# A change to a kernel

A Trainium2 kernel in raw Bass. Each change is traced through the code before it is run; then its result is given, and at the end why.

## The inputs

From the reference program:

~~~python
D_MODEL = 1024
BATCH = 1
SEQ = 512
DEPTH = 1
GRID_W = 64
CTX_LEN = 256
MIX_WIDTH = D_MODEL
FOURIER_HEAD_DIM = 64
FOURIER_WIDTH = MIX_WIDTH // 4
FOURIER_HEADS = FOURIER_WIDTH // FOURIER_HEAD_DIM
SSD_WIDTH = MIX_WIDTH - FOURIER_WIDTH
SSD_HEAD_DIM = 64
SSD_HEADS = SSD_WIDTH // SSD_HEAD_DIM
SSD_GROUPS = 4
SSD_STATE = 128
GROUP_STATE = SSD_GROUPS * SSD_STATE
CONV_WIDTH = 3
CHUNK = 128
D_FF = 2816
N_MOD = 9
MACARON_WEIGHT = 0.5
EPS = 1e-6
CONV_DIM = GROUP_STATE + SSD_WIDTH + GROUP_STATE
PROJ_WIDTH = FOURIER_WIDTH + SSD_WIDTH + CONV_DIM + 2 * SSD_HEADS
DEPTH_2 = 2
HEAD_DIM = 64
BLOCK = 128
ROPE_THETA = 10000.0
FOX_HEADS = 8
DSA_HEADS = 8
IDX_HEADS = 4
IDX_DIM = 64
DSA_TOPK_MAX = 256
RET_HEADS = 8
SWA_Q_HEADS = 8
SWA_KV_HEADS = 2
SWA_WINDOW = 128
N_BRANCH = 4
BRANCH_WIDTH = 8 * HEAD_DIM
N_IN = sum(COL_SIZES)
_drawn_inputs = setup_inputs
def setup_inputs(seed=0):
    out = dict(first_inputs(seed))
    for name, value in second_inputs(seed + 1).items():
        if name != "x":
            out[name + "_2"] = value
    return out
def setup_inputs(seed=0):
    import zlib
    import numpy as np
    out = dict(_drawn_inputs(seed))
    spreads = {}
    factors = {'conv_b': 2.938,
     'd_skip': 3.075,
     'forget_bias_2': 40.416,
     'ret_norm_2': 6.945,
     'attn_sinks_2': 97.107,
     'ffn_norm_2': 3.054,
     'conv_b_2': 5.849,
     'final_norm_2': 21.71}
    for name, (base, spread) in spreads.items():
        noise = np.random.default_rng([zlib.crc32(name.encode()), seed]).standard_normal(out[name].shape)
        drawn = base * np.exp(spread * noise) if base else spread * noise
        out[name] = jnp.asarray(drawn.astype(out[name].dtype))
    for name, factor in factors.items():
        out[name] = (out[name] * factor).astype(out[name].dtype)
    return out
~~~

## The kernel

This version passes the check below. Parts that the changes do not touch are left out, as marked.

~~~python
from contextlib import ExitStack
import numpy as np
import concourse.bass as bass
from concourse import mybir
F32 = mybir.dt.float32
F32R = mybir.dt.float32r
ALU = mybir.AluOpType
ACT = mybir.ActivationFunctionType
AX = mybir.AxisListType
D = 1024
L = 512
LC = 256
FF = 2816
NH = 12
# ... lines 15 to 18 left out
QA, KA, VA, FA, QB, KB, VB, QI, KI, WI, QC, KC, VC, GC, QD, KD, VD, GT = (
    0, 512, 1024, 1536, 1544, 2056, 2120, 2184, 2440, 2504, 2508, 3020, 3532, 4044, 4556, 5068, 5196, 5324)
def plan():
    s = []
    def fm(key, pieces):
        s.append((key, tuple(pieces), 0, 8, sum(p[3] for p in pieces)))
    def cols(key, name, i, at, n):
        for c in range(0, n, 128):
            fm(key, [(name, i, at + c, 128)])
    def tm(key, pieces):
        n = sum(p[3] for p in pieces)
        if 8 * n <= CAP:
            s.append((key, tuple(pieces), 0, 8, n))
        else:
            s.append((key, tuple(pieces), 0, 4, n))
            s.append((key, tuple(pieces), 4, 4, n))
    def ffn(n, g_name, g_at, u_name, u_at, d_name, i):
        for g in range(2):
            for j in range(11 * g, 11 * g + 11):
                fm(n, [(g_name, i, g_at + 128 * j, 128)])
                fm(n, [(u_name, i, u_at + 128 * j, 128)])
            for m in range(8):
                s.append((n, ((d_name, i, 128 * m, 128),), 11 * g, 6, 128))
                s.append((n, ((d_name, i, 128 * m, 128),), 11 * g + 6, 5, 128))
    ffn("ffn1", "ffn1_w_gate", 0, "ffn1_w_up", 0, "ffn1_w_down", 0)
    ffn("ffn1c", "ffn1_w_gate", 0, "ffn1_w_up", 0, "ffn1_w_down", 0)
    tm("dt", [("w_in", 0, DT0, 24)])
    tm("uf", [("w_in", 0, 0, 256)])
    cols("z", "w_in", 0, Z0, 768)
    tm("cdt", [("w_in", 0, DT0, 24)])
    cols("cxb", "w_in", 0, XS0, 1280)
    cols("xbc", "w_in", 0, C0, 1792)
    cols("wo", "w_out", 0, 0, 1024)
    ffn("ffn2", "ffn2_w_gate", 0, "ffn2_w_up", 0, "ffn2_w_down", 0)
# ... lines 53 to 61 stand in the diff
        tm("vbwf", [(w2, l, VB, 64), (w2, l, WI, 4), (w2, l, FA, 8)])
        cols("qa", w2, l, QA, 512)
# ... lines 64 to 82 stand in the diff
    return s
def offsets(stream):
    at, where, out = 0, {}, []
    for _, pieces, k0, nk, nc_ in stream:
# ... lines 87 to 90 left out
        out.append(where[k])
    return out, at
PAR = [("ada_b", 72), ("n1pre", 8), ("n1post", 8), ("mpre", 8), ("mpost", 8), ("n2pre", 8), ("n2post", 8),
# ... lines 94 to 149 left out
class Eng:
# ... lines 151 to 157 left out
    def do(self, fn, after=(), inc=True):
        self.wait(after)
        if not inc:
            fn(self.e)
            return None
        self.n += 1
        fn(self.e).then_inc(self.sem, 1)
        return (self.sem, self.n)
    def now(self):
        return (self.sem, self.n)
# ... lines 168 to 186 left out
class Ring:
    def __init__(self, aps):
        self.slots, self.i = [Slot(a) for a in aps], 0
    def take(self):
        for _ in self.slots:
            s = self.slots[self.i % len(self.slots)]
            self.i += 1
            if not s.out:
# ... lines 195 to 209 stand in the diff
def program(nc, WS, AW, XT, CT, FW, PR, CN, OUT):
    STREAM = plan()
    OFF, _ = offsets(STREAM)
    ctx = ExitStack()
    names = [0]
    def sbuf(stack, shape, dt=F32):
        names[0] += 1
        return stack.enter_context(nc.sbuf_tensor(f"b{names[0]}", shape, dt))
    with ctx:
        def sem(n):
            return ctx.enter_context(nc.semaphore(n))
        P = Eng(nc.tensor, sem("s_pe"))
        A = Eng(nc.scalar, sem("s_act"))
        V = Eng(nc.vector, sem("s_dve"))
        G = Eng(nc.gpsimd, sem("s_pool"))
        S = Eng(nc.sync, sem("s_sp"))
# ... lines 226 to 230 left out
        def dma(eng, out, in_, after=()):
            k = didx[0] % ND
            didx[0] += 1
            eng.wait([after, (dsem[k], dcount[k])] if dcount[k] else after)
            dcount[k] += 16
            eng.e.dma_start(out, in_).then_inc(dsem[k], 16)
            return (dsem[k], dcount[k])
# ... lines 238 to 241 left out
        HH = sbuf(ctx, [128, 8, L], F32R)
        HL = sbuf(ctx, [128, 8, L], F32R)
        par = sbuf(ctx, [128, NPAR])
        mod = sbuf(ctx, [128, 72, 2])
        gn = sbuf(ctx, [128, 9, 8])
        cc = sbuf(ctx, [128, 8, 2])
        io = sbuf(ctx, [128, 256])
        idr = sbuf(ctx, [128, 12], F32R)
        ident, ones = io[:, 0:128], io[:, 128:256]
        eps = sbuf(ctx, [128, 1])
        T = Ring([sbuf(ctx, [128, 512]) for _ in range(5)])
        TB = Ring([sbuf(ctx, [128, 512]) for _ in range(5)])
        PSt = [ctx.enter_context(nc.psum_tensor(f"ps{i}", [128, 512], F32)) for i in range(8)]
        PS = Ring(PSt[0:6])
        PY = Ring(PSt[6:8])
        def pv(name, i=0, n=1):
            return par[:, PAT[name] + i:PAT[name] + i + n]
        st = {"dma": 0, "split": 0, "use": 0}
        raw_tok, raw_free, split_tok, split_free = {}, [[] for _ in range(NR)], {}, [[] for _ in range(NS)]
        def pump_dma(limit):
            while st["dma"] < min(limit, len(STREAM)):
                c = st["dma"]
                _, _, _, nk, n = STREAM[c]
                k = c % NR
                S.wait(raw_free[k])
# ... lines 267 to 270 left out
        def pump_split(limit):
            while st["split"] < min(limit, len(STREAM)):
                c = st["split"]
                _, _, _, nk, n = STREAM[c]
# ... lines 275 to 285 left out
        def next_w(key):
            c = st["use"]
            assert STREAM[c][0] == key, (STREAM[c][0], key)
            st["use"] += 1
            _, _, k0, nk, n = STREAM[c]
            w = W()
            w.n, w.nk, w.k, w.k0 = n, nk, c % NS, k0
            pump_split(c + NS)
            w.tok = split_tok[c]
            w.hi = whi[w.k][:, 0:nk * n].rearrange("p (t n) -> p t n", t=nk)
            w.lo = wlo[w.k][:, 0:nk * n].rearrange("p (t n) -> p t n", t=nk)
            return w
        def done_w(w, tok):
            split_free[w.k] = [tok]
        def barrier():
            t = [e.now() for e in (P, A, V, G) if e.n] + [(dsem[k], dcount[k]) for k in range(ND) if dcount[k]]
# ... lines 302 to 307 stand in the diff
                a = after(k)
                for n, (u, v) in enumerate(((0, 0), (0, 1), (1, 0))):
# ... lines 310 to 315 stand in the diff
            while k < nk:
                w = next_w(key)
                t = mm3(b[:, 0:N], b.free, lambda i: (w.hi[:, i - k, :], w.lo[:, i - k, :]), src,
                        list(range(k, k + w.nk)), lambda i: [w.tok, rdy[i]], k == 0, k + w.nk == nk)
                done_w(w, t)
                k += w.nk
            return b, t
        def lin_fm(key, count, src, rdy, N, evac, nk=8):
            for m in range(count):
                b, t = fm_tile(key, nk, src, rdy, N)
                evac(m, b, t)
                yield
        def lin_tm(key, count, src, rdy, nb, evac):
            for c in range(count):
                banks, k = [PS.take() for _ in range(nb)], 0
                while k < 8:
                    w = next_w(key)
                    for tb in range(nb):
                        b = banks[tb]
                        t = mm3(b[:, 0:w.n], b.free,
                                lambda i: tuple(x[:, 128 * tb:128 * tb + 128] for x in src(i)),
                                lambda i: (w.hi[:, i - k, :], w.lo[:, i - k, :]), list(range(k, k + w.nk)),
                                lambda i: [w.tok, rdy[i]], k == 0, k + w.nk == 8)
                        if tb == nb - 1:
                            done_w(w, t)
                        if k + w.nk == 8:
                            evac(c, tb, b, t)
                    k += w.nk
                yield
# ... lines 345 to 348 left out
        class Norm:
            def __init__(self, N, n=8):
                self.b, self.N, self.n, self.i, self.held = PY.take(), N, n, 0, None
            def add(self, tile, tok):
# ... lines 353 to 397 left out
        def addnorm(dst, dtoks, tiles, toks, N, gain, nr, out):
            r, t = nr.finish()
            for i in range(8):
# ... lines 401 to 408 left out
                yield
        def src_of(hi, lo, N):
            return lambda k: (hi[:, k, 0:N], lo[:, k, 0:N])
        hsrc = src_of(HH, HL, L)
        d0 = dma(A, par[:, :], PR)
        d1 = dma(A, io[:, :], CN[:, 0:256])
        d2 = dma(A, X[:, :, :], XT.rearrange("p (t n) -> p t n", t=8))
        c_tok = [d1]
        e_tok = V.do(lambda e: e.memset(eps[:, :], 1e-6))
        i_tok = V.do(lambda e: e.tensor_copy(idr[:, :], io[:, 0:12]), [d1])
        m_tok = []
# ... lines 420 to 447 stand in the diff
            if half is None:
                f = lambda e: e.scalar_tensor_tensor(gn[:, i, :], s, 1.0, pv(gname, 0, 8), ALU.add, ALU.mult)
            else:
                f = lambda e: e.scalar_tensor_tensor(gn[:, i, :], s, half, pv(gname, 0, 8), ALU.mult, ALU.mult)
            return V.do(f, [mt[idx], d0])
        def shift(idx, which):
            return lambda i: mod[:, 8 * idx + i, which:which + 1]
        def gain(i):
            return lambda t: gn[:, i, t:t + 1]
        def parg(name, at=0):
            return lambda t: pv(name, at + t)
        def ffn(key, ph, Y, ytok, src, rdy, N, conv=None, norm=None):
            hh = sbuf(ph, [128, 11, N], F32R)
            hl = sbuf(ph, [128, 11, N], F32R)
            for g in range(2):
                hr = []
                for j in range(11):
                    jj = 11 * g + j
                    bg, tg = fm_tile(key, 8, src, rdy, N)
# ... lines 467 to 475 left out
                    else:
                        def taps(bb, tt, o, f):
                            w0, w1, w2 = (pv("cw2", conv * 132 + 44 * r + f) for r in range(3))
                            a = A.do(lambda e: e.activation(o[:, 0:N], bb[:, 0:N], ACT.Identity,
                                                            bias=pv("cb2", conv * 44 + f), scale=w2), [tt, o.free])
# ... lines 481 to 524 left out
        def conv_silu(out, b, t, ch, N, after):
            w0, w1, w2 = (pv("conv_w", 14 * r + ch) for r in range(3))
# ... lines 527 to 536 left out
        def turn(dst, src, nb, after):
            b = PS.take()
            for i in range(nb):
                p = P.do(lambda e: e.transpose(b[:, 128 * i:128 * i + 128], src[:, 128 * i:128 * i + 128], ident),
                         [after, b.free if i == 0 else None, c_tok], inc=(i == nb - 1))
            a = A.do(lambda e: e.activation(dst, b[:, 0:128 * nb].rearrange("p (i n) -> p i n", i=nb), ACT.Copy), [p])
            b.free = [a]
            return a, p
        def upto(strip, j, lo, n, ofs=0):
            at = 385 + lo - 128 * j + ofs
            return strip[:, at:at + n]
        pump_dma(NR)
# ... lines 549 to 555 stand in the diff
            barrier()
        cstk = ExitStack()
        CX = sbuf(cstk, [128, 8, LC])
        HC = sbuf(cstk, [128, 8, LC], F32R)
        LW = sbuf(cstk, [128, 8, LC], F32R)
        dcx = dma(A, CX[:, :, :], CT.rearrange("p (t n) -> p t n", t=8))
        cx = tiles_of(CX)
        rdyc = []
        ystk = ExitStack()
        yx, ytx = sbuf(ystk, [128, 8, L]), [None] * 8
        with ExitStack() as ph:
            ring = Ring([sbuf(ph, [128, 1024]) for _ in range(2)])
# ... lines 568 to 575 stand in the diff
                v = gains(*a_)
            m_tok = [v]
            barrier()
        toks, rdy = [], []
        with ExitStack() as ph:
            yc, ytc = sbuf(ph, [128, 8, LC]), [None] * 8
            hold = {}
            def side():
                yield from addnorm(x, [d2] * 8, tiles_of(yx), ytx, L, gain(1), nx, toks)
                yield from prenorm(x, toks, L, gain(2), shift(3, 0), [P.now()], rdy, HH, HL)
                hold["n"] = Norm(LC)
# ... lines 587 to 593 stand in the diff
        ystk.close()
        mx = ExitStack()
        h0 = sbuf(mx, [128, 2, 4, 192])
# ... lines 597 to 611 left out
        with ExitStack() as ph:
# ... lines 613 to 621 left out
            with ExitStack() as p2:
# ... lines 623 to 711 left out
                rdyc = []
# ... lines 713 to 715 left out
                barrier()
# ... lines 717 to 762 left out
            barrier()
# ... lines 764 to 781 left out
        state, arfree, gt_, ztoks, ybs = {}, [[None, None], [None, None]], {}, [None] * 6, {}
# ... lines 783 to 814 left out
        def u1(h, i):
            hp, hf, hb = h % 2, h, 12 + h
            lo, hi = 128 * i, 128 * i + 128
# ... lines 818 to 827 left out
            if i < 3:
                al = A.do(lambda e: e.activation(q[:, hi:512], ar[:, hp, 0, hi:512], ACT.Exp,
                                                 bias=nacol[:, i, hf:hf + 1]), [art, act_, q.free])
# ... lines 831 to 833 left out
        def u2(h, i):
            hf, hb = h, 12 + h
            lo, hi = 128 * i, 128 * i + 128
# ... lines 837 to 866 left out
        units = [(h, i) for h in range(NH) for i in range(4)]
# ... lines 868 to 881 left out
        rdy = [None] * 8
# ... lines 883 to 914 left out
        barrier()
        mx.close()
        cstk.close()
        with ExitStack() as ph:
# ... lines 919 to 929 left out
            barrier()
        with ExitStack() as ph:
# ... lines 932 to 938 left out
            barrier()
        for l in range(2):
            with ExitStack() as ph:
# ... lines 942 to 944 left out
                MG = sbuf(ph, [128, 8, L])
                yf = sbuf(ph, [128, 4, L])
                yh = sbuf(ph, [128, 4, L], F32R)
                yl = sbuf(ph, [128, 4, L], F32R)
                Q1, Q2 = sbuf(ph, [128, 4, L]), sbuf(ph, [128, 4, L])
                K1, V1 = sbuf(ph, [128, 4, L]), sbuf(ph, [128, 4, L])
                KB_, VB_ = sbuf(ph, [128, 2, L]), sbuf(ph, [128, 4, 76])
# ... lines 952 to 961 left out
                def rope(dst, toks_, free=None):
                    def ev(m, b, t):
                        q, r = T.take(), T.take()
                        a = A.do(lambda e: e.activation(q[:, :], b[:, :], ACT.Copy), [t, q.free])
                        for k in range(4):
                            o, i = 32 * k, 32 * (k ^ 1)
                            a = A.do(lambda e: e.activation(r[o:o + 32, :], b[i:i + 32, :], ACT.Copy), [r.free])
                        b.free = [a]
                        v = V.do(lambda e: e.tensor_tensor(q[:, :], q[:, :], cos, ALU.mult), [a, dc])
                        v2 = V.do(lambda e: e.tensor_tensor(r[:, :], r[:, :], sin, ALU.mult), [a])
                        v3 = V.do(lambda e: e.tensor_tensor(dst[:, m, :], r[:, :], q[:, :], ALU.add), [v, v2, free])
                        q.free = r.free = [v3]
                        toks_[m] = v3
                    return ev
                def keep(dst, toks_):
                    def ev(m, b, t):
                        toks_[m] = A.do(lambda e: e.activation(dst[:, m, :], b[:, :], ACT.Copy), [t])
                        b.free = [toks_[m]]
                    return ev
                def keep_tm(dst, toks_, w, free=None):
                    def ev(c, tb, b, t):
                        a = A.do(lambda e: e.activation(dst[:, tb, 256 * c:256 * c + w], b[:, 0:w], ACT.Copy),
                                 [t, free])
                        b.free = [a]
                        toks_.append(a)
                    return ev
                def heads(qT, kT, vt, q_tok, k_tok, v_tok, kof, vof, mask, spans, yt, yfree, extra=None, sink=None):
                    units = [(t, j, p_) for t in range(4) for j in range(4) for p_ in range(2)]
                    state, banks = {}, {}
                    def s1(u):
                        t, j, p_ = units[u]
                        h = 2 * t + p_
                        lo, hi = spans(j)
                        n = hi - lo
                        rows = slice(64 * p_, 64 * p_ + 64)
                        b = PS.take()
                        p = P.do(lambda e: e.matmul(b[:, 0:n], qT[rows, t, 128 * j:128 * j + 128],
                                                    kT[rows, kof(h), lo:hi], start=True, stop=(extra is None)),
                                 [q_tok[t], k_tok[kof(h)], b.free], inc=extra is None)
                        if extra is not None:
                            for k, row in enumerate((nFh, nFl)):
# ... lines 1003 to 1009 stand in the diff
                                                                  ALU.add, ALU.max, s[:, 0:1]), [p, mt_, Lg.free])
                        b.free = [v]
                        if sink is None:
                            v = V.do(lambda e: e.tensor_scalar(s[:, 1:2], s[:, 0:1], -1.0, None, ALU.mult), [v])
# ... lines 1014 to 1040 stand in the diff
                    def s3(u):
                        t, j, p_ = units[u]
                        h = 2 * t + p_
                        Pt, a, n, lo = state.pop(u)
                        if j == 0 and p_ == 0:
                            banks[t] = PY.take()
                        yb = banks[t]
                        nb = n // 128
                        for i in range(nb):
                            p = P.do(lambda e: e.matmul(
                                yb[64 * p_:64 * p_ + 64, 128 * j:128 * j + 128],
                                vt[:, lo // 128 + i, vof(h):vof(h) + 64], Pt[:, 128 * i:128 * i + 128],
                                start=(i == 0), stop=(i == nb - 1)),
                                [a, v_tok, yb.free if j == 0 else None], inc=(i == nb - 1))
                        Pt.free = [p]
# ... lines 1056 to 1072 stand in the diff
                        p = P.do(lambda e: e.matmul(b[:, 0:n], Q2[rows, h // 2, 128 * j:128 * j + 128],
                                                    KB_[rows, 0, 0:n], start=True, stop=True), [qit, kt[0], b.free])
                        q = TB.take()
                        a = A.do(lambda e: e.activation(q[:, 0:n], b[:, 0:n], ACT.Relu), [p, q.free])
                        b.free = [a]
                        if h == 0:
                            v = V.do(lambda e: e.tensor_scalar(sc[:, 0:n], q[:, 0:n], wi[:, j, 0:1], None, ALU.mult),
                                     [a, wit, sc.free])
                        else:
                            v = V.do(lambda e: e.scalar_tensor_tensor(sc[:, 0:n], q[:, 0:n], wi[:, j, h:h + 1],
# ... lines 1083 to 1092 stand in the diff
                    for r in range(16):
                        mx8 = top[:, 8 * (r % 2):8 * (r % 2) + 8]
                        v = V.do(lambda e: e.max(mx8, cur[:, 0:n]), [v])
                        v = V.do(lambda e: e.match_replace(cur[:, 0:n], mx8, cur[:, 0:n], -3e38), [v])
                        yield
                    m8t[j] = V.do(lambda e: e.tensor_scalar(m8[j][:, 0:n], cur[:, 0:n], -2e38, 8.0 * NEG,
                                                            ALU.is_gt, ALU.mult), [v])
                    yield
                def retention(yt, yfree, D0, D1):
                    units = [(h, i) for h in range(8) for i in range(4)]
                    state, banks, dhs = {}, {}, {}
                    ring = Ring([D0, D1])
                    def c1(u):
# ... lines 1106 to 1117 left out
                        s, tk = dhs[h]
# ... lines 1119 to 1124 left out
                    def c2(u):
                        h, i = units[u]
                        q, v, n = state.pop(u)
                        if i == 0 and h % 2 == 0:
                            banks[h // 2] = PY.take()
                        yb = banks[h // 2]
                        p = P.do(lambda e: e.matmul(yb[64 * (h % 2):64 * (h % 2) + 64, 128 * i:512],
                                                    V1[:, i, 64 * h:64 * h + 64], q[:, 0:n],
                                                    start=(i == 0), stop=(i == 3)), [v, vtt, yb.free])
                        q.free = [p]
# ... lines 1135 to 1141 stand in the diff
                        p = P.do(lambda e: e.matmul(b[:, :], blk[:, :], r[:, :], start=True, stop=True),
                                 [a, dc, b.free])
                        v = V.do(lambda e: e.tensor_tensor(d[:, :], r[:, :], b[:, :], ALU.subtract), [p, d.free])
                        b.free = [v]
                        a = A.do(lambda e: e.activation(r[:, :], d[:, :], ACT.Square), [v])
                        yield
                        b = PS.take()
                        p = P.do(lambda e: e.matmul(b[:, :], blk[:, :], r[:, :], start=True, stop=True), [a, b.free])
                        a = A.do(lambda e: e.activation(r[:, :], b[:, :], ACT.Sqrt, bias=eps[:, :]), [p])
                        b.free = [a]
                        v = V.do(lambda e: e.reciprocal(r[:, :], r[:, :]), [a])
                        yt[t] = V.do(lambda e: e.scalar_tensor_tensor(yf[:, t, :], d[:, :], pv("rn", 4 * l + t),
# ... lines 1154 to 1188 stand in the diff
                                         [v, mgt[mm]])
                                q.free = [v]
                            mgt[mm] = v
                            yield
                def take_y(yt):
                    out = [split(yh[:, t, :], yl[:, t, :], yf[:, t, :], [yt[t], y_free[0]]) for t in range(4)]
                    return out, [o for t in out for o in t]
                mgt, m8t, sel_p, y_free = [None] * 8, [None] * 4, [None], [None]
                flat_mg = MG[:, :, :].rearrange("p a b -> p (a b)")
# ... lines 1198 to 1202 left out
                qit, kt, vtt = [None] * 2, [None] * 2, []
# ... lines 1204 to 1206 left out
                def forget():
                    for i in range(4):
                        v = V.do(lambda e: e.scalar_tensor_tensor(
                            lf[:, i, :], VB_[:, i, 68:76], -1.0, pv("fb", 8 * l, 8), ALU.mult, ALU.subtract),
                            [vtt])
                    v = softplus(lf[:, :, :], [tmp[:, i, :, :] for i in range(4)], [v])
                    yield
                    b = PS.take()
                    for j in range(4):
                        p = P.do(lambda e: e.matmul(b[0:8, :], lf[:, j, :], upto(strip, j, 0, 512),
                                                    start=(j == 0), stop=(j == 3)),
                                 [v, dst_, b.free if j == 0 else None])
                    v = V.do(lambda e: e.tensor_scalar(nF, b[0:8, :], 8.0, None, ALU.mult), [p])
                    b.free = [v]
                    nft.append(split(nFh, nFl, nF, [v]))
# ... lines 1222 to 1268 stand in the diff
                def ev_w(m, b, t):
                    nt[m] = V.do(lambda e: e.tensor_tensor(X[:, m, :], X[:, m, :], b[:, :], ALU.add), [t, toks[m]])
                    b.free = [nt[m]]
                run(lin_fm("wo2", 8, hsrc, rdy, L, ev_w))
                toks, rdy = nt, []
                run(prenorm(x, toks, L, parg("fn", 8 * l), None, [P.now()], rdy, HH, HL))
                barrier()
            with ExitStack() as ph:
                Y, yt = sbuf(ph, [128, 8, L]), [None] * 8
                run(ffn("ffnb", ph, Y, yt, hsrc, rdy, L, conv=l))
# ... lines 1279 to 1283 left out
                barrier()
# ... lines 1285 to 1289 left out
        for i in range(8):
# ... lines 1291 to 1293 left out
            tk = dma(S, OUT[:, 512 * i:512 * i + 512], q[:, :], [v])
            q.free = [tk]
            ot.append(tk)
        S.wait(ot)
        assert st["use"] == len(STREAM)
def kernel(**inputs):
# ... lines 1300 to 1304 left out
    def cols(v, n):
        return v.reshape(n, 128).T
# ... lines 1307 to 1313 left out
    for (_, pieces, k0, nk, n), at in zip(stream, off):
# ... lines 1315 to 1323 left out
    par = {
        "ada_b": cols(g["ada_b"], 72), "n1pre": cols(g["ffn1_norm_pre"], 8), "n1post": cols(g["ffn1_norm_post"], 8),
        "mpre": cols(g["mix_norm_pre"], 8), "mpost": cols(g["mix_norm_post"], 8),
        "n2pre": cols(g["ffn2_norm_pre"], 8), "n2post": cols(g["ffn2_norm_post"], 8),
        "conv_w": cols(g["conv_w"], 42), "conv_b": cols(g["conv_b"], 14),
        "dskip": rep(g["d_skip"]), "ssdn": cols(g["ssd_norm"], 6),
        "c": cols(g["c"], 8), "cctx": cols(g["c_ctx"], 8),
        "dtb": rep(g["dt_bias"]), "alog": rep(g["a_log"]),
        "an": cols(g["attn_norm_2"], 16), "rn": cols(g["ret_norm_2"], 8), "fn": cols(g["ffn_norm_2"], 16),
        "cw2": cols(g["conv_w_2"], 264), "cb2": cols(g["conv_b_2"], 88), "fin": cols(g["final_norm_2"], 8),
        "sink": rep(g["attn_sinks_2"]), "fb": rep(g["forget_bias_2"]),
    }
    pr = _np.concatenate([par[k] for k, _ in PAR], axis=1)
# ... lines 1337 to 1343 stand in the diff
    args = [nc.dram_tensor(k, a.shape, _mybir.dt.float32, kind="ExternalInput").ap() for k, a in arrays.items()]
    out = nc.dram_tensor("out_0", (128, 4096), _mybir.dt.float32, kind="ExternalOutput").ap()
    program(nc, *args, out)
    r = _run(nc, [arrays], core_ids=[0])
    y = r.results[0]["out_0"].reshape(128, 8, 512)
    return y.transpose(2, 1, 0).reshape(1, 512, 1024)
~~~

## The check

Each version is built for the chip and then run in the instruction-level simulator with its race detector on. The run must end, and the outputs must be finite and agree with the reference within bounds. A version can fail by a data race, a semaphore race, a deadlock, NaN or inf, wrong values, a read of memory that it has not written, or a refusal by the build. The simulator fills memory that was never written with NaN and refuses most reads of bytes that still belong to an earlier tile.

## Change 1, to the kernel above

~~~diff
--- before.py
+++ after.py
@@ -53,9 +53,18 @@
     for l in range(2):
         w2 = "w_in_2"
         def branch(n):
+            if n == 0:
+                cols("gt", w2, l, GT, 1024)
+                after_first()
             for m in range(0, 8, 2):
+                if n > 0:
+                    cols("gt", w2, l, GT + 1024 * n + 128 * m, 256)
                 s.append(("br", (("w_branch_2", (l, n), 128 * m, 256),), 0, 4, 256))
-                cols("gt", w2, l, GT + 1024 * n + 128 * m, 256)
+        def after_first():
+            cols("qd", w2, l, QD, 512)
+            cols("kc", w2, l, KC, 512)
+            tm("vc", [(w2, l, VC, 256)])
+            tm("vc", [(w2, l, VC + 256, 256)])
         cols("qi", w2, l, QI, 256)
         fm("kbi", [(w2, l, KI, 64), (w2, l, KI, 64)])
         fm("kbi", [(w2, l, KB, 64), (w2, l, KB, 64)])
@@ -64,19 +73,15 @@
         cols("ka", w2, l, KA, 512)
         tm("va", [(w2, l, VA, 256)])
         tm("va", [(w2, l, VA + 256, 256)])
-        cols("qb", w2, l, QB, 512)
         fm("kd", [(w2, l, KD, 64), (w2, l, KD, 64)])
         fm("kd", [(w2, l, KD + 64, 64), (w2, l, KD + 64, 64)])
         tm("vd", [(w2, l, VD, 128)])
-        cols("qd", w2, l, QD, 512)
+        cols("qb", w2, l, QB, 512)
         branch(0)
-        cols("kc", w2, l, KC, 512)
-        tm("vc", [(w2, l, VC, 256)])
-        tm("vc", [(w2, l, VC + 256, 256)])
         cols("qc", w2, l, QC, 512)
         branch(1)
+        cols("gc", w2, l, GC, 512)
         branch(3)
-        cols("gc", w2, l, GC, 512)
         branch(2)
         cols("wo2", "w_out_2", l, 0, 1024)
         ffn("ffnb", "w_up_2", 0, "w_up_2", FF, "w_down_2", l)
@@ -195,15 +200,6 @@
                 s.out = True
                 return s
         raise AssertionError("all slots of a ring are held")
-def run(fore, back=(), pace=1.0):
-    back, due = iter(back), 0.0
-    for _ in fore:
-        due += pace
-        while due >= 1.0:
-            due -= 1.0
-            next(back, None)
-    for _ in back:
-        pass
 def chain(*gens):
     for g in gens:
         yield from g
@@ -302,6 +298,25 @@
             for e in (P, A, V, G):
                 e.wait(t)
             return t
+        bg = {"gen": None, "rate": 0.0, "due": 0.0}
+        def tick(us):
+            gen = bg["gen"]
+            if gen is None:
+                return
+            bg["due"] += us * bg["rate"]
+            while bg["due"] >= 1.0:
+                bg["due"] -= 1.0
+                bg["gen"] = None
+                next(gen, None)
+                bg["gen"] = gen
+        def run(fore, back=(), rate=0.0):
+            back = iter(back)
+            bg.update(gen=back, rate=rate, due=0.0)
+            for _ in fore:
+                pass
+            bg["gen"] = None
+            for _ in back:
+                pass
         def mm3(ps, ps_free, lhs, rhs, ks, after, first=True, last=True):
             t = None
             for k in ks:
@@ -310,6 +325,9 @@
                     begin, end = first and k == ks[0] and n == 0, k == ks[-1] and n == 2
                     t = P.do(lambda e: e.matmul(ps, lhs(k)[u], rhs(k)[v], start=begin, stop=last and end),
                              [a, ps_free if begin else None], inc=end)
+                if k != ks[-1]:
+                    tick(3 * ps.shape[-1] / 2400.0)
+            tick(3 * ps.shape[-1] / 2400.0)
             return t
         def fm_tile(key, nk, src, rdy, N):
             b, k = PS.take(), 0
@@ -420,28 +438,41 @@
         cat = [A.do(lambda e: e.activation(cc[:, :, 0], pv("c", 0, 8), ACT.Silu), [d0]),
                A.do(lambda e: e.activation(cc[:, :, 1], pv("cctx", 0, 8), ACT.Silu), [d0])]
         mt = [None] * 9
-        def ada(ring, order):
-            pend = []
-            def load(m):
-                s = ring.take()
-                pend.append((m, s, dma(S, s[:, :], AW[m], s.free)))
-            def use():
-                m, s, tk = pend.pop(0)
-                b = PS.take()
-                for k in range(8):
-                    p = P.do(lambda e: e.matmul(b[:, 0:2], s[:, 128 * k:128 * k + 128], cc[:, k, :],
-                                                start=(k == 0), stop=(k == 7)), [tk, cat, b.free], inc=k == 7)
+        def ada(ring, blocks):
+            pend, todo = [], [(n, kp) for n in blocks for kp in range(4)]
+            def load():
+                if todo:
+                    n, kp = todo.pop(0)
+                    s = ring.take()
+                    pend.append((n, kp, s, dma(S, s[:, :], AW[4 * n + kp], s.free)))
+            for _ in range(len(ring.slots)):
+                load()
+            while pend:
+                n, kp, s, tk = pend.pop(0)
+                if kp == 0:
+                    b = PS.take()
+                for k in range(2):
+                    p = P.do(lambda e: e.matmul(b[0:2, :], cc[:, 2 * kp + k, :], s[:, 512 * k:512 * k + 512],
+                                                start=(kp == 0 and k == 0), stop=(kp == 3 and k == 1)),
+                             [tk, cat, b.free], inc=k == 1)
                 s.free = [p]
-                v = V.do(lambda e: e.tensor_scalar(mod[:, m, :], b[:, 0:2], pv("ada_b", m), None, ALU.add), [p, d0])
-                b.free = [v]
-                mt[m // 8] = v
-            for m in order:
-                if len(pend) == len(ring.slots):
-                    use()
+                load()
+                if kp == 3:
+                    q = T.take()
+                    a = A.do(lambda e: e.activation(q[0:2, :], b[0:2, :], ACT.Copy), [p, q.free])
+                    b.free = [a]
                     yield
-                load(m)
-            while pend:
-                use()
+                    b = PS.take()
+                    for i in range(4):
+                        p = P.do(lambda e: e.transpose(b[:, 2 * i:2 * i + 2], q[0:2, 128 * i:128 * i + 128],
+                                                       ident[0:2, 0:2]), [a, b.free], inc=i == 3)
+                    q.free = [p]
+                    bv = b[:, 0:8].rearrange("p (i w) -> p i w", w=2)
+                    for w in range(2):
+                        v = V.do(lambda e: e.tensor_tensor(mod[:, 4 * n:4 * n + 4, w], bv[:, :, w],
+                                                           pv("ada_b", 4 * n, 4), ALU.add), [p, d0])
+                    b.free = [v]
+                    mt[n // 2] = v
                 yield
         def gains(i, idx, which, gname, half):
             s = mod[:, 8 * idx:8 * idx + 8, which]
@@ -549,7 +580,7 @@
         x = tiles_of(X)
         with ExitStack() as ph:
             ring = Ring([sbuf(ph, [128, 1024]) for _ in range(12)])
-            run(ada(ring, range(16)))
+            run(ada(ring, range(4)))
             m_tok = [gains(0, 1, 0, "n1pre", None), gains(6, 1, 1, "n1pre", None)]
             rdy = []
             run(prenorm(x, [d2] * 8, L, gain(0), shift(0, 0), [], rdy, HH, HL))
@@ -568,8 +599,8 @@
             nx = Norm(L)
             def side():
                 yield from prenorm(cx, [dcx] * 8, LC, gain(6), shift(0, 1), [], rdyc, HC, LW)
-                yield from ada(ring, range(16, 72))
-            run(ffn("ffn1", ph, yx, ytx, hsrc, rdy, L, norm=nx), side(), 2.2)
+                yield from ada(ring, range(4, 18))
+            run(ffn("ffn1", ph, yx, ytx, hsrc, rdy, L, norm=nx), side(), 0.3)
             for a_ in ((1, 2, 0, "n1post", 0.5), (2, 4, 0, "mpre", None), (3, 5, 0, "mpost", 1.0),
                        (4, 7, 0, "n2pre", None), (5, 8, 0, "n2post", 0.5), (7, 2, 1, "n1post", 0.5),
                        (8, 4, 1, "mpre", None)):
@@ -587,7 +618,7 @@
             class Late:
                 def add(self, tile, tok):
                     hold["n"].add(tile, tok)
-            run(ffn("ffn1c", ph, yc, ytc, src_of(HC, LW, LC), rdyc, LC, norm=Late()), side(), 1.0)
+            run(ffn("ffn1c", ph, yc, ytc, src_of(HC, LW, LC), rdyc, LC, norm=Late()), side(), 0.3)
             toks_c = []
             run(addnorm(cx, [dcx] * 8, tiles_of(yc), ytc, LC, gain(7), hold["n"], toks_c))
             barrier()
@@ -1003,7 +1034,7 @@
                                 p = P.do(lambda e: e.matmul(b[:, 0:n], idr[0:8, h:h + 1].to_broadcast([8, 128]),
                                                             row[:, lo:hi], start=False, stop=(k == 1)), [extra],
                                          inc=k == 1)
-                        Lg, Pm = TB.take(), TB.take()
+                        Lg = TB.take()
                         mk, mt_ = mask(j)
                         s = stat[:, u, :]
                         v = V.do(lambda e: e.tensor_tensor_reduce(Lg[:, 0:n], b[:, 0:n], mk, 0.125, -3e38,
@@ -1014,27 +1045,26 @@
                         else:
                             v = V.do(lambda e: e.tensor_scalar(s[:, 1:2], s[:, 0:1], sink(h), -1.0, ALU.max, ALU.mult),
                                      [v])
-                        a = A.do(lambda e: e.activation(Pm[:, 0:n], Lg[:, 0:n], ACT.Exp, bias=s[:, 1:2],
-                                                        accum_out=s[:, 2:3]), [v, Pm.free])
+                        a = A.do(lambda e: e.activation(Lg[:, 0:n], Lg[:, 0:n], ACT.Exp, bias=s[:, 1:2],
+                                                        accum_out=s[:, 2:3]), [v])
                         if sink is not None:
                             a = A.do(lambda e: e.activation(s[:, 3:4], sink(h), ACT.Exp, bias=s[:, 1:2]), [v])
-                        state[u] = (Lg, Pm, a, n, lo)
+                        state[u] = (Lg, a, n, lo)
                     def s2(u):
-                        Lg, Pm, a, n, lo = state[u]
+                        Lg, a, n, lo = state[u]
                         s = stat[:, u, :]
                         v = None
                         if sink is not None:
                             v = V.do(lambda e: e.tensor_tensor(s[:, 2:3], s[:, 2:3], s[:, 3:4], ALU.add), [a])
                         v = V.do(lambda e: e.reciprocal(s[:, 4:5], s[:, 2:3]), [a, v])
-                        v = V.do(lambda e: e.tensor_scalar(Lg[:, 0:n], Pm[:, 0:n], s[:, 4:5], None, ALU.mult), [v])
-                        Pm.free = [v]
+                        v = V.do(lambda e: e.tensor_scalar(Lg[:, 0:n], Lg[:, 0:n], s[:, 4:5], None, ALU.mult), [v])
                         b = PS.take()
                         for i in range(n // 128):
                             p = P.do(lambda e: e.transpose(b[:, 128 * i:128 * i + 128],
                                                            Lg[:, 128 * i:128 * i + 128], ident),
                                      [v, b.free], inc=(i == n // 128 - 1))
                         Lg.free = [p]
-                        Pt = TB.take()
+                        Pt = T.take()
                         a = A.do(lambda e: e.activation(Pt[:, 0:n], b[:, 0:n], ACT.Copy), [p, Pt.free])
                         b.free = [a]
                         state[u] = (Pt, a, n, lo)
@@ -1056,17 +1086,19 @@
                         if j == 3 and p_ == 1:
                             yt[t] = A.do(lambda e: e.activation(yf[:, t, :], yb[:, :], ACT.Copy), [p, yfree])
                             yb.free = [yt[t]]
-                    for k in range(len(units) + 2):
-                        if 0 <= k - 2:
-                            s3(k - 2)
-                        if 0 <= k - 1 < len(units):
-                            s2(k - 1)
+                    for k in range(len(units) + 4):
+                        if 0 <= k - 4:
+                            s3(k - 4)
+                            yield
+                        if 0 <= k - 2 < len(units):
+                            s2(k - 2)
+                            yield
                         if k < len(units):
                             s1(k)
-                        yield
+                            yield
                 def select(j):
                     n = 128 * (j + 1)
-                    sc, wk = T.take(), T.take()
+                    sc = T.take()
                     for h in range(4):
                         rows = slice(64 * (h % 2), 64 * (h % 2) + 64)
                         b = PS.take()
@@ -1083,10 +1115,11 @@
                                                                       sc[:, 0:n], ALU.mult, ALU.add), [a, v])
                         q.free = [v]
                         sel_p[0] = [p]
+                        yield
                     v = V.do(lambda e: e.tensor_tensor(sc[:, 128 * j:n], sc[:, 128 * j:n], cm[:, 384:512], ALU.add),
                              [v, dc])
                     v = V.do(lambda e: e.tensor_copy(m8[j][:, 0:n], sc[:, 0:n]), [v])
-                    sc.free = wk.free = [v]
+                    sc.free = [v]
                     yield
                     top = stat[:, 0:16, :].rearrange("p a b -> p (a b)")
                     cur = m8[j]
@@ -1135,7 +1168,7 @@
                         state["p"] = p
                     def norm(t):
                         yb, p = banks[t], state["p"]
-                        r, d = TB.take(), TB.take()
+                        r, d = T.take(), T.take()
                         a = A.do(lambda e: e.activation(r[:, :], yb[:, :], ACT.Copy), [p, r.free])
                         yb.free = [a]
                         b = PS.take()
@@ -1154,35 +1187,49 @@
                                                                       r[:, :], ALU.mult, ALU.mult), [v, yfree])
                         r.free = d.free = [yt[t]]
                         yield
-                    for k in range(len(units) + 1):
-                        if k >= 1:
-                            c2(k - 1)
+                    for k in range(len(units) + 3):
+                        if k >= 3:
+                            c2(k - 3)
+                            yield
                         if k < len(units):
                             c1(k)
+                            yield
+                        if k >= 3 and (k - 3) % 8 == 7:
+                            yield from norm((k - 3) // 8)
+                def gate(mm):
+                    b2, t2 = fm_tile("gt", 8, hsrc, rdy, L)
+                    return b2, t2
+                def gates_first():
+                    for mm in range(8):
+                        b2, t2 = gate(mm)
+                        mgt[mm] = A.do(lambda e: e.activation(MG[:, mm, :], b2[:, :], ACT.Sigmoid), [t2, nft])
+                        b2.free = [mgt[mm]]
                         yield
-                        if k >= 1 and (k - 1) % 8 == 7:
-                            yield from norm((k - 1) // 8)
                 def branch(first, yr):
                     for m in range(0, 8, 2):
-                        w, bs = next_w("br"), []
+                        qs = []
+                        if not first:
+                            for j in range(2):
+                                b2, t2 = gate(m + j)
+                                q = T.take()
+                                a = A.do(lambda e: e.activation(q[:, :], b2[:, :], ACT.Sigmoid), [t2, q.free])
+                                b2.free = [a]
+                                qs.append((q, a))
+                        w = next_w("br")
                         for j in range(2):
-                            b = PS.take()
+                            mm, b = m + j, PS.take()
                             t = mm3(b[:, :], b.free,
                                     lambda k: (w.hi[:, k, 128 * j:128 * j + 128], w.lo[:, k, 128 * j:128 * j + 128]),
                                     lambda k: (yh[:, k, :], yl[:, k, :]), list(range(4)), lambda k: [w.tok, yr[k]])
-                            bs.append((b, t))
-                        done_w(w, t)
-                        y_free[0] = [t]
-                        for j in range(2):
-                            (b, t), mm = bs[j], m + j
-                            b2, t2 = fm_tile("gt", 8, hsrc, rdy, L)
-                            q = T.take()
-                            a = A.do(lambda e: e.activation(q[:, :], b2[:, :], ACT.Sigmoid), [t2, q.free])
-                            b2.free = [a]
+                            if j == 1:
+                                done_w(w, t)
+                                y_free[0] = [t]
                             if first:
-                                v = V.do(lambda e: e.tensor_tensor(MG[:, mm, :], b[:, :], q[:, :], ALU.mult), [a, t])
-                                b.free = q.free = [v]
+                                v = V.do(lambda e: e.tensor_tensor(MG[:, mm, :], b[:, :], MG[:, mm, :], ALU.mult),
+                                         [mgt[mm], t])
+                                b.free = [v]
                             else:
+                                q, a = qs[j]
                                 v = V.do(lambda e: e.tensor_tensor(q[:, :], b[:, :], q[:, :], ALU.mult), [a, t])
                                 b.free = [v]
                                 v = V.do(lambda e: e.tensor_tensor(MG[:, mm, :], MG[:, mm, :], q[:, :], ALU.add),
@@ -1222,47 +1269,49 @@
                     yield
                 nft = []
                 qa, ka, va = [None] * 4, [None] * 4, []
-                run(chain(lin_fm("qa", 4, hsrc, rdy, L, keep(Q1, qa)), lin_fm("ka", 4, hsrc, rdy, L, keep(K1, ka)),
-                          lin_tm("va", 2, hsrc, rdy, 4, keep_tm(V1, va, 256))),
-                    chain(forget(), select(1), select(2), select(3)), 4.0)
-                barrier()
                 ya, yb_, yc_, yd = [None] * 4, [None] * 4, [None] * 4, [None] * 4
                 qb, kd, vd_, qd = [None] * 4, [None] * 2, [], [None] * 4
-                run(chain(lin_fm("qb", 4, hsrc, rdy, L, rope(Q2, qb, sel_p[0])),
+                run(chain(lin_fm("qa", 4, hsrc, rdy, L, keep(Q1, qa)), lin_fm("ka", 4, hsrc, rdy, L, keep(K1, ka)),
+                          lin_tm("va", 2, hsrc, rdy, 4, keep_tm(V1, va, 256)),
                           lin_fm("kd", 2, hsrc, rdy, L, rope(KD_, kd)),
                           lin_tm("vd", 1, hsrc, rdy, 4, keep_tm(VD_, vd_, 128))),
+                    chain(forget(), select(1), select(2), select(3)), 1.0)
+                sfree = [V.now()]
+                run(chain(lin_fm("qb", 4, hsrc, rdy, L, rope(Q2, qb, sel_p[0])), gates_first()),
                     heads(Q1, K1, V1, qa, ka, va, lambda h: h // 2, lambda h: 64 * h,
                           lambda j: (cm[:, 384 - 128 * j:512], dc), lambda j: (0, 128 * (j + 1)), ya, None,
-                          extra=nft), 3.0)
+                          extra=nft), 1.6)
                 fr1 = P.now()
                 y_free[0] = [fr1]
                 yr, yfree = take_y(ya)
-                run(chain(lin_fm("qd", 4, hsrc, rdy, L, rope(Q1, qd, fr1)), branch(True, yr)),
+                qt, kt2, vtt2 = [None] * 4, [None] * 4, []
+                run(chain(lin_fm("qd", 4, hsrc, rdy, L, rope(Q1, qd, fr1)),
+                          lin_fm("kc", 4, hsrc, rdy, L, rope(K1, kt2, fr1)),
+                          lin_tm("vc", 2, hsrc, rdy, 4, keep_tm(V1, vtt2, 256, fr1)), branch(True, yr)),
                     heads(Q2, KB_, VB_, qb, kt, vtt, lambda h: 1, lambda h: 0,
                           lambda j: (cm[:, 384:512], dc) if j == 0 else (m8[j][:, 0:128 * (j + 1)], m8t[j]),
-                          lambda j: (0, 128 * (j + 1)), yb_, yfree), 3.0)
+                          lambda j: (0, 128 * (j + 1)), yb_, yfree), 1.2)
                 fr2 = P.now()
                 yr, yfree = take_y(yb_)
-                qt, kt, vtt = [None] * 4, [None] * 4, []
-                run(chain(lin_fm("kc", 4, hsrc, rdy, L, rope(K1, kt, fr1)),
-                          lin_tm("vc", 2, hsrc, rdy, 4, keep_tm(V1, vtt, 256, fr1)),
-                          lin_fm("qc", 4, hsrc, rdy, L, rope(Q2, qt, fr2)), branch(False, yr)),
+                run(chain(lin_fm("qc", 4, hsrc, rdy, L, rope(Q2, qt, fr2)), branch(False, yr)),
                     heads(Q1, KD_, VD_, qd, kd, vd_, lambda h: h // 4, lambda h: 64 * (h // 4),
                           lambda j: (cm[:, 384:512], dc) if j == 0 else (band, dc),
                           lambda j: (0, 128) if j == 0 else (128 * j - 128, 128 * j + 128), yd, yfree,
-                          sink=lambda h: pv("sink", 8 * l + h)), 2.0)
+                          sink=lambda h: pv("sink", 8 * l + h)), 1.2)
+                fr3 = P.now()
                 yr, yfree = take_y(yd)
-                bfree = [P.now(), V.now(), A.now()]
-                run(branch(False, yr), retention(yc_, yfree, KB_[:, 0, :], KB_[:, 1, :]), 5.0)
+                kt, vtt = kt2, vtt2
+                bfree = [fr2, V.now(), A.now()]
                 gtok = [None] * 4
                 def ev_g(m, b, t):
-                    q = T.take()
-                    a = A.do(lambda e: e.activation(q[:, :], b[:, :], ACT.Silu), [t, q.free])
-                    b.free = [a]
-                    v = V.do(lambda e: e.tensor_tensor(yf[:, m, :], yf[:, m, :], q[:, :], ALU.mult), [a, yc_[m]])
-                    q.free = [v]
+                    gtok[m] = A.do(lambda e: e.activation(Q1[:, m, :], b[:, :], ACT.Silu), [t, fr3])
+                    b.free = [gtok[m]]
+                run(chain(lin_fm("gc", 4, hsrc, rdy, L, ev_g), branch(False, yr)),
+                    retention(yc_, yfree, KB_[:, 0, :], KB_[:, 1, :]), 1.1)
+                for m in range(4):
+                    v = V.do(lambda e: e.tensor_tensor(yf[:, m, :], yf[:, m, :], Q1[:, m, :], ALU.mult),
+                             [yc_[m], gtok[m]])
                     gtok[m] = split(yh[:, m, :], yl[:, m, :], yf[:, m, :], [v, y_free[0]])
-                run(lin_fm("gc", 4, hsrc, rdy, L, ev_g))
                 run(branch(False, gtok))
                 rdy = [split(HH[:, i, :], HL[:, i, :], MG[:, i, :], [mgt[i], P.now()]) for i in range(8)]
                 nt = [None] * 8
@@ -1337,7 +1386,7 @@
     def fm(x):
         x = x.reshape(x.shape[1], 8, 128)
         return _np.ascontiguousarray(x.transpose(2, 1, 0)).reshape(128, -1)
-    aw = _np.ascontiguousarray(g["ada_w"][0].reshape(8, 128, 72, 128).transpose(2, 1, 0, 3)).reshape(72, 128, 1024)
+    aw = _np.ascontiguousarray(g["ada_w"][0].reshape(4, 2, 128, 18, 512).transpose(3, 0, 2, 1, 4)).reshape(72, 128, 1024)
     arrays = {"in_w": ws, "in_ada": aw, "in_x": fm(g["x"]), "in_ctx": fm(g["ctx"]), "in_fw": _np.ascontiguousarray(g["fourier_w"][0]),
               "in_par": _np.ascontiguousarray(pr), "in_const": constants()}
     nc = _bacc.Bacc("TRN2", target_bir_lowering=False, num_devices=1)
~~~

### Trace

1. The diff, in order.
 - `plan`: reorders the weight stream (kd, vd before qb; eight gt tiles after qb; then qd, kc, vc; gt pairs before each later br; gc before branch 3).
 - `run`/`tick`/`mm3`: background generators now advance inside the foreground's matmul loops.
 - `ada`: `cc` becomes stationary, 512 columns move, then Copy to a T tile, four transposes, two adds into `mod`; AW is relaid.
 - The side rates change to 0.3.
 - `heads`: Pm goes away, Pt moves to ring T, lag becomes 2 and 4.
 - `select`: `wk` goes, yields are added.
 - Retention: `norm` moves to T, lag becomes 3.
 - `gates_first` writes MG; `branch` holds two T tiles.
 - The mixer loses one barrier, and kd/vd, kc/vc and gc move earlier; gc's Silu lands in Q1.

2. Does the stream match consumption? The kernel uses qa, ka, va, kd, vd; then qb and 8 gt; then qd, kc, vc and four br for n=0. Next come qc, then (gt, gt, br) four times for n=1; gc, then the same for n=3; the same for n=2; wo2. `branch(n)` for n>0 emits `cols(..., 256)`, two tiles, before each br, and `after_first()` sits between the gt tiles and the br entries of n=0. Every `next_w` key agrees.

3. AW layout. `reshape(4,2,128,18,512).transpose(3,0,2,1,4)` gives [n, kp, p, k, col], so row kp*256+k*128+p meets `cc[:, 2*kp+k, :]`. Block n covers columns 512n onward, and transpose i lands in `b[:, 2i:2i+2]`, added into `mod[:, 4n+i, w]` with `ada_b` 4n+i. First trip n=0 fills 0..3; n=3 fills 12..15 and sets `mt[1]`, which `gains(0,1,...)` reads; n=17 fills 68..71 and sets `mt[8]`. Output `b[0:2,:]` is 2 KiB, one bank, which the Trainium skill's PSUM page permits. Start is set only at kp=0,k=0 and stop at kp=3,k=1. The bank is held across yields, so no other group can clear its bits.

4. Who orders `ident` before ada's first transpose? `ident` is `io[:,0:128]`, written by `d1`. The new transpose waits `[a, b.free]`; `turn` also names `c_tok`. Here `a` is an ACT copy waiting p, and p waits `tk` and `cat`; `cat` waits only d0. The second PS slot has an empty free list in block 0, so VectorE's wait on d1 does not reach TensorE. The DMA page states that DMAs from one issuer are not ordered by their queue, so d0's arrival does not cover d1.

5. One other path exists. `dma` makes its issuer wait for the previous user of `dsem[k]` before reusing it. d0, d1, d2 hold k=0,1,2. `pump_dma(NR)` precedes ada, and its copy lines are left out; if each chunk uses one `dma`, the fourth AW load has index NR+6. S then waits for d1 before it when ND+1 <= NR+6, and TensorE inherits that through `tk`. ND and NR are left out. This is a possible race, not an established one.

6. Rings under interleaving. PS has six slots. `lin_tm` holds four and a background step holds one, freed before its yield. In ffn1 the foreground tiles plus one ada bank fit on the printed lines. In heads, T holds Pt of units k-3 and k-2 after s2 at iteration k (k=4: s3(0) frees first, then s2(2), leaving units 1 and 2). A foreground branch holds two q: four of five. Rope also adds two. TB holds Lg of two units. In retention, norm's r and d plus branch's two q make four of T; c1's allocation is left out.

7. In-place use of Lg. Exp writes Lg after the VectorE token v. The reciprocal waits `a`, the multiply waits the reciprocal, and the transposes wait the multiply. The ring keeps the slot until `Lg.free=[p]`. Closed by those waits.

8. Does `hold["n"]` exist before Late.add? Each ffn1c gate or up `fm_tile` ticks 8 × 0.32 us × 0.3 = 0.77 step. Gate and up tiles of g=0 give 16.9, the downs 8.4, and g=1's gate/up 16.9: about 42 steps before the second downs. The old pace gave about 30 if there was one yield per tile pair and per down, so the new count is larger. The yields of `ffn` and `prenorm` are left out, but nothing printed turns this around.

9. Removed barrier after the first run. `stat`: select uses it through VectorE, each step waiting the token of the one before, so VectorE has waited the last `match_replace` before heads writes `s[:,0:1]` on VectorE; and ACT's accumulator write waits a later VectorE token. Q2: rope(Q2) waits `sel_p[0]`, evaluated after select(3), whose last matmul it names. MG: `gates_first` waits `nft`, the end of forget's chain through lf, strip and nF. Whether `nFh`, `nFl` or `wi` live in `flat_mg` is in left-out lines. `y_free[0] = [fr1]` guards yh and yl against heads' last reads, and fits nFh and nFl lying there, without proving it.

10. KD_ and VD_ are filled earlier. They survived the first branch's MG writes before, so they do not lie in MG. KB_ as D0/D1: `bfree` carries fr2, after the last TensorE read of KB_.

11. K1 and V1 get kc and vc during heads b with `fr1`, taken after heads a's last TensorE instruction, the reader of both. Q2 gets qc after fr2. Q1 gets Silu(gc) after fr3; its last reader is heads d. `kt, vtt = kt2, vtt2` is set before retention's body runs, and heads b received the old list as an argument.

12. yf, yh, yl. Each heads after the first writes yf after `yfree`, the splits' tokens. `take_y` waits `y_free[0]`, set to the last br matmul. The closing loop waits `yc_[m]` and `gtok[m]`, multiplies yf by Q1, then splits after v and `y_free[0]`. MG in the first branch reads ACT's sigmoid after `mgt[mm]`; later adds wait `mgt[mm]` again.

13. Deadlock: every wait names a token already issued in one linear trace. Background steps take no weight slots, and `bg["gen"]=None` blocks re-entry. Closed.

14. Weighing. Stream, layout, tokens and printed ring counts hold. The riskiest new access is ada's read of `ident`, with no explicit wait on d1; only the DMA semaphore reuse in `dma` can order it, and its constants are left out. If that reuse comes too late, the first failure is a data race between d1's write and TensorE's read. The alias question for MG ranks below. The forecast leans narrowly to a pass, resting on `eng.wait([after, (dsem[k], dcount[k])])`.

Verdict before the run: it passes the check (chance of passing: 57 in 100).

### Result

The version failed with a data race.

~~~text
RaceCondition: Single-core race (core 0)
READ(b17) without proper synchronization with prior op WRITE(b17) that updates s_d1 to 16, but this READ only waited on s_d1 >= 0. The prior op is SDMA packets on HWDGE queue of Activation (qActDynamicHW) engines 0,1,2,3,4,5,6,7,8,9,10,11,12,13,14,15 (#1 on engine 0).
Prior Instruction I-50 : ACT DMACopy out=[dt.float32@b17_set:[[256, 128], [1, 256]]] in=[dt.float32@in_const_set:[[12680, 128], [1, 256]]] queue=qActDynamicHW mode=Copy oob_is_err=True cce_op=AluOpType.bypass single_packet=False ant_dge_precooked=True  update:S[s_d1]+=16
Current Instruction I-105 :  PE Matmult wait:S[s_act]>=3 out=[dt.float32@ps1_set:[[512, 128], [1, 2]]] in=[dt.float32@b17_set:[[256, 2], [1, 2]], dt.float32@b20_set:[[512, 2], [1, 128]]] start_tensor_calc=True stop_tensor_calc=True is_transpose=True tile_size=(32, 128) tile_position=(0, 0) 
~~~

## Trying a fix

Step 4 found this. `b17` is `io`, loaded as `d1`; its [256, 2] by [1, 2] read is `ident[0:2, 0:2]`. The Matmult I-105 waits for `s_act` at 3 only, hence `s_d1` >= 0. The transpose must name `c_tok`, as `turn` does; the other printed `ident` read follows a barrier.

~~~diff
--- before.py
+++ after.py
@@ -466,5 +466,5 @@
                     for i in range(4):
                         p = P.do(lambda e: e.transpose(b[:, 2 * i:2 * i + 2], q[0:2, 128 * i:128 * i + 128],
-                                                       ident[0:2, 0:2]), [a, b.free], inc=i == 3)
+                                                       ident[0:2, 0:2]), [a, b.free, c_tok], inc=i == 3)
                     q.free = [p]
                     bv = b[:, 0:8].rearrange("p (i w) -> p i w", w=2)
~~~

`c_tok` holds `d1`, so TensorE waits for the full 16 of that load before it reads `ident`. The load is issued before `ada` and depends on nothing in it, so no cycle or extra slot arises. What remains are faults that this early stop may have hidden: what shares bytes with `MG`, `KD_` and `VD_` now that one barrier is gone. Those rest on left-out lines, so the lean towards a pass is moderate. Chance of passing: 66 in 100.

The patched version passed the check.

The pass confirms that the missing wait was the only fault the check meets here. `c_tok` cures it: it names the one load that fills `io`, and takes back no part of the change. The worries over what shares bytes with `MG` and `KD_` rested on left-out lines; the pass reports no such fault, though the patched version was not run on a chip.

## Why change 1 failed

The rule is in the Trainium skill's page "DMA: Bandwidth & Descriptors": a DMA's data has landed only at its full semaphore count, and nothing orders DMAs across the 16 engines. Before the change `ada` had no transpose and never read `ident`, so its matmuls needed no wait on `d1`.

A chip has the same hole. TensorE has by then waited for the four `AW` loads of the first block, which makes stale bytes unlikely but does not exclude them (not run).

The trace in hindsight. Step 14 went wrong. Step 4 had traced the exact read, waits and missing edge, and step 5 then set against it a path through semaphore reuse in `dma`: S waiting for `d1` before an AW load, if `ND+1 <= NR+6`. That inequality was never established, yet step 14 rested the pass on `eng.wait([after, (dsem[k], dcount[k])])`.

The printed code favoured the other reading. `turn`, the neighbouring user of `ident`, names `c_tok`, and `i_tok` names `d1` for its own read of `io`. An accidental wait should not have outweighed an absent one. The run shows that no such reuse reached TensorE before the transpose.

The second worry, that `flat_mg` might hold `nFh` or `nFl` while `gates_first` writes MG, concerns code that the patched version leaves unchanged. No race was reported there.

To carry over. When a rewrite makes an engine read a DMA-filled constant for the first time, such as an identity for a new transpose, check that this engine's own waits, direct or inherited, reach that DMA's full count. Do not credit an incidental semaphore-reuse wait unless its arithmetic is established.
